# A change to a kernel

A Trainium2 kernel in raw Bass. Each change is traced through the code before it is run; then its result is given, and at the end why.

## The inputs

From the reference program:

~~~python
D_MODEL = 2048
BATCH = 1
SEQ = 512
DEPTH = 1
DEC_BATCH = 1
DEC_SEQ = 64
PAST_LEN = 512
CHUNK = 64
HEAD_DIM = 64
N_HEADS_A = D_MODEL // (2 * HEAD_DIM)
N_KV_A = max(1, N_HEADS_A // 8)
Q_PER_KV = N_HEADS_A // N_KV_A
N_HEADS_B = D_MODEL // (2 * HEAD_DIM)
WINDOW = 128
WIN_CHUNKS = WINDOW // CHUNK
ROPE_THETA = 10000.0
D_FF = 4 * D_MODEL
D_PLE = 256
Q_BLOCK = 128
LN_EPS = 1e-5
ATTN_SCALE = HEAD_DIM ** -0.5
D_A = N_HEADS_A * HEAD_DIM
D_KV_A = N_KV_A * HEAD_DIM
D_B = N_HEADS_B * HEAD_DIM
D_MIX = D_A + D_B
D_IN = D_A + 2 * D_KV_A + 3 * D_B + N_HEADS_B
SPLITS = (D_A, D_A + D_KV_A, D_A + 2 * D_KV_A, D_A + 2 * D_KV_A + D_B,
          D_A + 2 * D_KV_A + 2 * D_B, D_A + 2 * D_KV_A + 3 * D_B)
DEEPNORM_ALPHA = (2.0 * DEPTH) ** 0.25
DEEPNORM_BETA = (8.0 * DEPTH) ** -0.25
kernel_name = "hybrid_swa_sink_fox_stream_step"
_drawn_inputs = setup_inputs
def setup_inputs(seed: int = 0) -> dict:
    key = jax.random.key(seed)
    ks = jax.random.split(key, 24)
    n = jax.random.normal
    f32 = jnp.float32
    swa_len = min(WINDOW, PAST_LEN)
    return {
        "x_prompt": n(ks[0], (BATCH, SEQ, D_MODEL), f32),
        "x_sample": n(ks[1], (DEC_BATCH, DEC_SEQ, D_MODEL), f32),
        "p_prompt": n(ks[2], (DEPTH, BATCH, SEQ, D_PLE), f32),
        "p_sample": n(ks[3], (DEPTH, DEC_BATCH, DEC_SEQ, D_PLE), f32),
        "cache_swa_k": n(ks[4], (DEPTH, DEC_BATCH, swa_len, N_KV_A, HEAD_DIM), f32),
        "cache_swa_v": n(ks[5], (DEPTH, DEC_BATCH, swa_len, N_KV_A, HEAD_DIM), f32),
        "cache_fox_k": n(ks[6], (DEPTH, DEC_BATCH, PAST_LEN, N_HEADS_B, HEAD_DIM), f32),
        "cache_fox_v": n(ks[7], (DEPTH, DEC_BATCH, PAST_LEN, N_HEADS_B, HEAD_DIM), f32),
        "cache_fox_logf": jax.nn.log_sigmoid(3.0 + n(ks[8], (DEPTH, DEC_BATCH, PAST_LEN, N_HEADS_B), f32)),
        "ln0_g": 1.0 + 0.02 * n(ks[9], (D_MODEL,), f32),
        "ln0_b": 0.02 * n(ks[10], (D_MODEL,), f32),
        "w_in": n(ks[11], (DEPTH, D_MODEL, D_IN), f32) * D_MODEL ** -0.5,
        "b_f": 3.0 + 0.5 * n(ks[12], (DEPTH, N_HEADS_B), f32),
        "sinks": n(ks[13], (DEPTH, N_HEADS_A), f32),
        "w_o": n(ks[14], (DEPTH, D_MIX, D_MODEL), f32) * (D_MIX ** -0.5 * DEEPNORM_BETA),
        "ln1_g": 1.0 + 0.02 * n(ks[15], (DEPTH, D_MODEL), f32),
        "ln1_b": 0.02 * n(ks[16], (DEPTH, D_MODEL), f32),
        "w_up": n(ks[17], (DEPTH, D_MODEL, D_FF), f32) * D_MODEL ** -0.5,
        "w_down": n(ks[18], (DEPTH, D_FF, D_MODEL), f32) * (D_FF ** -0.5 * DEEPNORM_BETA),
        "ln2_g": 1.0 + 0.02 * n(ks[19], (DEPTH, D_MODEL), f32),
        "ln2_b": 0.02 * n(ks[20], (DEPTH, D_MODEL), f32),
        "w_pg": n(ks[21], (DEPTH, D_MODEL, D_MODEL), f32) * D_MODEL ** -0.5,
        "b_pg": 0.02 * n(ks[22], (DEPTH, D_MODEL), f32),
        "w_pe": n(ks[23], (DEPTH, D_PLE, D_MODEL), f32) * D_PLE ** -0.5,
    }
def setup_inputs(seed=0):
    import zlib
    import numpy as np
    out = dict(_drawn_inputs(seed))
    spreads = {}
    factors = {'cache_fox_logf': 64.0,
     'ln0_g': 2.766,
     'sinks': 44.536,
     'ln1_g': 2.931,
     'ln1_b': 3.098,
     'ln2_g': 9.548,
     'ln2_b': 9.408,
     'b_pg': 64.0,
     'cache_fox_k': 3.13,
     'cache_fox_v': 4.035,
     'ln0_b': 4.527}
    for name, (base, spread) in spreads.items():
        noise = np.random.default_rng([zlib.crc32(name.encode()), seed]).standard_normal(out[name].shape)
        drawn = base * np.exp(spread * noise) if base else spread * noise
        out[name] = __import__('jax').numpy.asarray(drawn.astype(out[name].dtype))
    for name, factor in factors.items():
        out[name] = (out[name] * factor).astype(out[name].dtype)
    return out
~~~

## The kernel

This version passes the check below. Parts that the changes do not touch are left out, as marked.

~~~python
import concourse.bass as bass
from concourse import mybir
from contextlib import ExitStack
D = 2048
PROMPT, SAMPLE = 512, 64
TOK = PROMPT + SAMPLE
HALF = TOK // 2
KT = D // 128
PAST = 512
WIN = 128
PAD = 16
PAIRS = 8
# ... lines 13 to 16 left out
NEG = -(2.0 ** 100)
# ... lines 18 to 20 left out
U_FOX = U_QA + 2 * PAIRS
U_O = U_FOX + 6 * PAIRS
# ... lines 23 to 29 left out
T_FOX = T_QA + PAIRS
T_O = T_FOX + 3 * PAIRS
# ... lines 32 to 80 left out
F_ALL = TOK + PAST
F_HI = F_X
F_LO = F_HI + F_ALL
F_NHI = F_LO + F_ALL
# ... lines 85 to 91 stand in the diff
LAST_SLOTS = {4: [0], 5: [1, 2], **{c: [c - 3] for c in range(6, 13)}, 13: [10, 11], 14: [12, 13]}
LAST_READY = 10
def lin(const, i, step):
    return const if i is None else i * step + const
class Chain:
    def __init__(self, eng, sem):
        self.eng, self.sem, self.n, self.i, self.step, self.start = eng, sem, 0, None, 0, 0
# ... lines 99 to 129 left out
LN_PARTS = ((0, ROWS_0, 0, 3), (0, ROWS_0, 3, 5), (1, ROWS_1, 0, 3), (1, ROWS_1, 3, 6), (2, ROWS_0, 0, 5))
def ln_tokens(p):
    L, rows, a, b = LN_PARTS[p]
    return rows[a][0], rows[b - 1][0] + rows[b - 1][1]
# ... lines 134 to 139 left out
def tokens_of(h):
    return slice(0, TOK) if h is None else slice(HALF * h, HALF * h + HALF)
def step_of(s):
    return (s % 2, s // 2)
def span(kind, j):
    head, qt = step_of(j)
    if kind == "swa":
        keys = 128 if qt == 0 else 256 if qt < 4 else WIN + SAMPLE
        return 512 * (j % 2) + (SINK_A if head == 0 else SINK_B - keys), 1 + keys
    return (512 * (j % 2), 128 * (qt + 1)) if qt < 4 else (0, PAST + SAMPLE)
def turn_width(kind, qt):
    if kind == "swa":
        return 128 if qt == 0 else 256 if qt < 4 else 128
    return 128 * (qt + 1) if qt < 4 else 5 * SAMPLE
def build(nc, t):
# ... lines 155 to 158 left out
    with outer:
        def sb(name, shape, dt=f32, scope=outer):
            return scope.enter_context(nc.sbuf_tensor(name, shape, dt))
        def sem(name):
            return outer.enter_context(nc.semaphore(name))
# ... lines 164 to 206 left out
        tri_f = sb("tri_f", [128, 128], f32, early)
        swa = ExitStack()
        sums = sb("sums", [128, 2, TOK], f32, swa)
# ... lines 210 to 223 stand in the diff
        z_t = sb("z_t", [128, TOK], f32, swa)
        rot = sb("rot", [128, TOK], f32, swa)
        rot2 = sb("rot2", [128, TOK], f32, swa)
# ... lines 227 to 230 left out
        swa.close()
        fox = ExitStack()
        fq1 = sb("fq1", [128, 2, TOK], f32r, fox)
# ... lines 234 to 245 stand in the diff
        mlp = ExitStack()
        t_f = sb("t_f", [128, 8, 4, 2, HALF], f32, mlp)
        mlp.close()
# ... lines 249 to 274 left out
        hid_saved_at = nc.dram_tensor("hid_operands", [7, 128, 2, FF_PAIRS, HALF], f32, kind="Internal").ap()
        h_at = nc.dram_tensor("h_rows", [128, KT, TOK], f32, kind="Internal").ap()
# ... lines 277 to 305 left out
        masks = sem("masks")
# ... lines 307 to 310 left out
        ident_landed, st_turned, st_taken = sem("ident_landed"), sem("st_turned"), sem("st_taken")
        va_out = sem("va_out")
        ln_mul, ln_h, ln_scaled = sem("ln_mul"), sem("ln_h"), sem("ln_scaled")
        x_hi_done, x_ready = sem("x_hi_done"), sem("x_ready")
        half_mul, half_h, half_hi, half_ready = sem("half_mul"), sem("half_h"), sem("half_hi"), sem("half_ready")
        half_done = sem("half_done")
# ... lines 317 to 322 stand in the diff
            "f_exp", "f_arg", "f_log", "f_w", "f_sum", "f_hi", "f_rows", "f_saved"))
        clogf_landed = sem("clogf_landed")
        scored = sem("scored")
        negmax = sem("negmax")
# ... lines 327 to 355 left out
        OP_KV = 4
        OP_FOX_A = OP_KV + 2 * PAIRS
        OP_FOX_P = OP_KV
# ... lines 359 to 363 left out
        def sink_col(pair, head, i, dp):
            if i is None:
                return sinks[:, 2 * pair + head:2 * pair + head + 1].to_broadcast([128, 2])
            return sinks[:, bass.ds(i * (2 * dp) + (2 * pair + head), 1)].to_broadcast([128, 2])
        def sink_places(head):
            at = (SINK_A, SINK_B)[head]
# ... lines 370 to 392 left out
        def staging(x):
            return x[:, 0:7, HALF:TOK]
        def late_staging(v, part):
# ... lines 396 to 402 stand in the diff
        @block.sync
        def _(sp):
            sp.dma_start(ident_f[:, :], t["ident"]).then_inc(ident_landed, 16)
# ... lines 406 to 458 left out
        @block.tensor
        def _(pe):
            def products(dst, hi, lo, xh, xl, first, last, begin=False, parts=(0, 1)):
                ins = None
                for a, (w, x) in enumerate(((hi, xh), (hi, xl), (lo, xh))):
# ... lines 464 to 469 left out
            def tile(n, u, i=None, dn=0, du=0, x_gen=None, between=None, c0=0, free=None):
                wait_freed(pe, n - 2 if free is None else free, i, dn)
                for c in range(KT):
# ... lines 473 to 479 left out
                    cut = slice(128 * (c % 8), 128 * (c % 8) + 128)
# ... lines 481 to 483 left out
            def half_tile(n, u):
                wait_freed(pe, n - 2)
                for h in range(2):
                    for c in range(KT):
# ... lines 488 to 490 left out
                        cut = slice(128 * (c % 8), 128 * (c % 8) + 128)
# ... lines 492 to 494 left out
            def half_quad(n, u, L, x_gen, widths=(128,) * 4, between=None):
# ... lines 496 to 498 left out
                for c, h in half_order():
# ... lines 500 to 509 left out
                    for j, width in enumerate(widths):
# ... lines 511 to 516 left out
            def quad(n, u, x_gen, widths=(128,) * 4):
# ... lines 518 to 520 left out
                for c in range(KT):
# ... lines 522 to 525 left out
                    for j, width in enumerate(widths):
# ... lines 527 to 531 left out
            def block_product(dst, hi, lo, bh, bl, first, last):
                for a, (w, b) in enumerate(((hi, bh), (hi, bl), (lo, bh))):
                    ins = nc.tensor.matmul(dst, w, b, start=first and a == 0, stop=last and a == 2, skip_group_check=True)
                return ins
            def up_operand(s, k):
                if s in TEMP:
                    return t_r[:, k, TEMP[s], 0, :], t_r[:, k, TEMP[s], 1, :]
                kt, cut = {P1: (k, slice(0, HALF)), P2: (8 + k, slice(0, HALF)), P3: (8 + k, slice(HALF, TOK))}[s]
# ... lines 540 to 583 left out
            def product(g):
# ... lines 585 to 588 left out
                if n < UPS:
                    up_free(n, s)
                    for k in range(8):
                        if n == 0 and s == P6:
                            pe.wait_ge(temp_ready, k + 1)
                        cut = slice(128 * k, 128 * k + 128)
                        ins = block_product(dst, o_hi[slot][:, cut], o_lo[slot][:, cut], *up_operand(s, k),
                                            fresh and k == 0, k == 7)
                else:
# ... lines 598 to 601 left out
                    for r in range(2):
                        for k in range(4):
                            cut = slice(512 * r + 128 * k, 512 * r + 128 * k + 128)
# ... lines 605 to 618 left out
            def ln_turn(start, stop):
                pe.wait_ge(ident_landed, 16)
                for i in range(start, stop):
# ... lines 622 to 627 left out
                    for k in range(4):
                        ins = nc.tensor.transpose(stat_bank(i)[0:n, 128 * k:128 * k + 128],
                                                  acc[:, 4 * q + k, first:first + n], ident_f[:, :])
                    ins.then_inc(st_turned, 1)
            def ln_shift(src):
                for h in range(2):
                    ins = nc.tensor.matmul(misc_halves(0)[:, h, :], mean_w[:, 0:1].to_broadcast([128, 128]), halves(src)[:, h, :], start=True, stop=True)
                ins.then_inc(ln_shifted, 1)
            def ln_sums(p):
                pe.wait_ge(last_s1 if p == 2 else ln_s1, 1 if p == 2 else 1 + KT)
                pe.wait_ge(last_s2 if p == 2 else ln_s2, 1 if p == 2 else 1 + KT)
                L, rows, a, b = LN_PARTS[p]
                for k, (first, n) in enumerate(rows[a:b]):
                    for m, sum_ in enumerate((S1, S2)):
# ... lines 642 to 644 left out
            def ln_broadcast(p, eye):
                L, rows, a, b = LN_PARTS[p]
                for what in range(2):
                    pe.wait_ge((ln_var, ln_rstd)[what], p + 1)
                    for tt in range(a, b):
                        first, n = rows[tt][0] - rows[a][0], rows[tt][1]
                        v = mv[0:n, tt, 0:1] if what == 0 else lnv[0:n, 3, tt:tt + 1]
                        ins = nc.tensor.matmul(ln_bank(p, what)[:, first:first + n], v.to_broadcast([n, 128]), eye[0:n, 0:n],
                                               start=True, stop=True)
                    ins.then_inc(ln_spread, 1)
            def attend(kind, j, pair, i=None, dp=0):
                g0, dg = STEPS * pair, STEPS * dp
                q1, k1, k2 = (sq1, sk1, sk2) if kind == "swa" else (fq1, fk1, fk2)
                p, pt = (s_p, s_pt) if kind == "swa" else (f_p, f_pt)
                if j < STEPS:
                    head, qt = step_of(j)
                    if j == 0:
# ... lines 662 to 674 stand in the diff
                        if mask is not None:
                            m, mw = mask
                            last = nc.tensor.matmul(scores_ps[:, at + width - mw:at + width], ident_r[:, :], m,
                                                    start=False, stop=True)
                        return last
                    at = 512 * (j % 2)
# ... lines 681 to 689 stand in the diff
                    else:
                        if qt < 4:
                            ins = score(at, 128 * (qt + 1), k1, k2, 0, (tri_r[:, :], 128))
                        else:
                            score(0, PAST, fc1, fc2, 0)
                            ins = score(512, SAMPLE, k1, k2, PROMPT, (tri_r[:, 64:128], SAMPLE))
                    ins.then_inc(scored, 1)
                if 3 <= j <= STEPS + 2:
                    s = j - 3
                    head, qt = step_of(s)
                    pe.wait_ge(normed, lin(g0 + s + 1, i, dg))
                    pe.wait_ge(turn_out, lin(g0 + s + 1, i, dg))
                    if qt == 4 and i is not None:
                        settle(pe)
                    cols_ = key_cols(kind, qt, head)
                    for k, col in enumerate(cols_):
                        if qt < 4:
# ... lines 707 to 712 left out
                if j >= 5 and j % 2 == 1:
                    s = j - 4
                    qt = step_of(s)[1]
                    pe.wait_ge(turn_out, lin(g0 + s + 2, i, dg))
                    if qt == 4:
                        pe.wait_ge(exp_done, lin(g0 + STEPS + 2, i, dg))
                    if qt == 4 and kind == "fox":
                        pe.wait_ge(cv_landed, lin(16 * (pair - PAIRS) + 16, i, 16 * dp))
                    width = 128 if qt < 4 else SAMPLE
                    dst = out_ps[:, 128 * qt:128 * qt + 128] if qt < 4 else scores_ps[:, 512 - SAMPLE:512]
                    vals = value_tiles(kind, qt)
                    for k, (vt, at) in enumerate(vals):
                        keys = SAMPLE if qt == 4 and k == len(vals) - 1 else 128
                        for head in range(2):
                            rows = slice(64 * head, 64 * head + 64)
                            ins = nc.tensor.matmul(dst[rows], vt[0:keys, at, rows],
                                                   pt[0:keys, head, width * k:width * k + width],
# ... lines 730 to 732 left out
            def key_cols(kind, qt, head):
                if kind == "swa":
                    first = 1 - head
                    return [first] if qt == 0 else [first, first + 128]
                return [128 * k for k in range(qt + 1)]
            def value_tiles(kind, qt):
                if kind == "swa":
                    return [(sv, 0)] if qt == 0 else [(sv, qt - 1), (sv, qt)] if qt < 4 else [(sv, 5), (sv, 4)]
                return [(fv, k) for k in range(qt + 1)] if qt < 4 else [(c_v, k) for k in range(4)] + [(fv, 4)]
# ... lines 742 to 747 left out
            ln_broadcast(0, ident_f)
            ln_turn(16, 20)
            def second_spread(c, h):
                if (c, h) == (6, 0):
                    ln_broadcast(1, ident_f)
            half_quad(T_KV, U_KV, 0, 0, (128, 128, 16, 128), between=second_spread)
            def swa_between(c, pair, i=None, dp=0):
                if pair:
                    swa_rest(c, pair - 1, i, dp)
                if c == SWA_FIRST:
                    pe.wait_ge(op_dve, lin(OP_KV + 2 * pair + 2, i, 2 * dp))
                if c >= SWA_FIRST:
                    attend("swa", SWA_SLOTS[c], pair, i, dp)
            def swa_rest(c, pair, i=None, dp=0):
                if SWA_SLOTS.get(KT + c, SLOTS) < SLOTS:
                    attend("swa", SWA_SLOTS[KT + c], pair, i, dp)
            def swa_keys_ready():
# ... lines 765 to 772 stand in the diff
                    pe.wait_ge(va_out, 1)
                    turn_values(va_t).then_inc(va_turned, 1)
                if c == SWA_FIRST:
                    swa_keys_ready()
# ... lines 777 to 781 left out
            def fox_between(c, q, i=None, dp=0, slots=FOX_SLOTS):
                pair = PAIRS + q
                if c == 2:
                    wait_freed(pe, T_FOX + 3 * q, i, 3 * dp)
                    pe.wait_ge(exp_done, lin(STEPS * pair + 2, i, STEPS * dp))
                    pe.wait_ge(out_free, lin(2 * pair + 1, i, 2 * dp))
                    turn_values(v_t).then_inc(v_turned, 1)
                if c == min(slots):
# ... lines 790 to 793 left out
                    pe.wait_ge(zeroed_p, ZERO_ALL)
                for j in slots.get(c, ()):
                    attend("fox", j, pair, i, dp)
# ... lines 797 to 800 left out
            tile(T_FOX, U_FOX, between=lambda c: swa_between(c, PAIRS - 1))
            tile(T_FOX + 1, U_FOX + 2, between=lambda c: swa_rest(c, PAIRS - 1))
# ... lines 803 to 848 left out
            for u in range(4):
                slot = ring_slot(U_PE + u)
                pe.wait_ge(w_split, RING + U_PE + u + 1)
                for j in range(4):
# ... lines 853 to 855 left out
                    for k in range(2):
                        cut = slice(512 * k + 128 * j, 512 * k + 128 * j + 128)
# ... lines 858 to 871 left out
        @block.scalar
        def _(act):
            def copy(out, in_, scale=1.0, func=ACT.Copy):
                return nc.scalar.activation(out, in_, func, scale=scale)
            def split(u, i, du):
# ... lines 877 to 880 left out
                copy(w_hi[:, ring_slot(u), :], w_raw[:, ring_slot(u), :]).then_inc(w_hi_done, 1)
# ... lines 882 to 886 left out
            def ln_root(p):
                L, rows, a, b = LN_PARTS[p]
# ... lines 889 to 892 left out
            def ln_mean(p):
                act.wait_ge(ln_spread, 2 * p + 1)
                a, b = ln_tokens(p)
                copy(MEANS[LN_PARTS[p][0]][:, a:b], ln_bank(p, 0)).then_inc(ln_mu, 1)
            def ln_apply_halves(L, u, between):
                for c, h in half_order():
# ... lines 899 to 907 left out
                    copy(x_hi[:, c, at], acc[:, c, at]).then_inc(half_hi if half else x_hi_done, 1)
                    if L == 0 and half:
                        ahead.upto(u + min(1 + c // 2, 3))
            def ln_apply(L, gen, u, first=0, last=KT):
                for c in range(first, last):
# ... lines 913 to 919 left out
                    copy(x_hi[:, c, :], acc[:, c, :]).then_inc(x_hi_done, 1)
            def attend(kind, j, pair, i=None, dp=0):
                g0, dg = STEPS * pair, STEPS * dp
                p, pt = (s_p, s_pt) if kind == "swa" else (f_p, f_pt)
                if j < STEPS:
                    head, qt = step_of(j)
                    act.wait_ge(negmax, lin(g0 + j + 1, i, dg))
                    act.wait_ge(turned, lin(g0 + 2 + max(0, j - 3), i, dg))
                    at, width = span(kind, j)
# ... lines 929 to 931 left out
                if 3 <= j <= STEPS + 2:
                    s = j - 3
                    head, qt = step_of(s)
                    act.wait_ge(turned, lin(g0 + s + 3, i, dg))
                    act.wait_ge(weighed, lin(g0 + s + 1, i, dg))
                    width = turn_width(kind, qt)
                    copy(pt[:, s % 2, 0:width], turn_ps[:, 0:width]).then_inc(turn_out, 1)
                if j in (12, 14):
                    act.wait_ge(weighed, lin(g0 + 2 + (8 if j == 12 else 10), i, dg))
                    kt = lin(pair, i, dp)
                    dst = feature_tile(acc, kt)
                    if j == 12:
                        copy(dst[:, 0:PROMPT], out_ps[:, :]).then_inc(out_free, 1)
                    else:
                        copy(dst[:, PROMPT:TOK], scores_ps[:, 512 - SAMPLE:512]).then_inc(out_free, 1)
                        if kind == "swa" and (i is not None or pair < PAIRS - 1):
                            sinks_in(pair + 1, i, dp)
            def sinks_in(pair, i=None, dp=0):
                copy(sink_places(0), sink_col(pair, 0, i, dp))
                copy(sink_places(1), sink_col(pair, 1, i, dp)).then_inc(sinks_set, 1)
            act.sem_inc(exp_done, 2)
# ... lines 953 to 959 stand in the diff
            ln_root(0)
            ln_mean(0)
            ahead.upto(0)
            def second_first(c, h):
# ... lines 964 to 967 left out
                if h is None:
                    for dst, name in FURTHER[c - LEAD::KT - LEAD]:
                        act.dma_start(dst, t[name]).then_inc(consts, 16)
            act.wait_ge(cols_landed, 16)
            ln_apply_halves(0, U_KV, second_first)
# ... lines 973 to 979 stand in the diff
            window(sk1, ck_t, (CACHE_COL, CACHE_COL + WIN))
            act.wait_ge(tile_done, 1)
            copy(halves(z_t[:, :]), tile_ps(T_KV)).then_inc(z_ready, 1)
            act.wait_ge(tile_done, 2)
            copy(halves(va_t[:, :]), tile_ps(T_KV + 1)).then_inc(va_out, 1)
            ahead.upto(U_KV + 9)
            def query_tile(att, i=None, dp=0):
                act.wait_ge(tile_done, lin(T_QA + att + 1, i, dp))
                act.wait_ge(turned_z, lin(5 * att + 5, i, 5 * dp))
                copy(halves(z_t[:, :]), tile_ps(T_QA + att)).then_inc(z_ready, 1)
# ... lines 990 to 995 left out
            copy(sv[:, 0:4, :], scores_ps[:, 0:512].rearrange("p (a b) -> p a b", a=4)).then_inc(sv_ready, 1)
            copy(sv[0:64, 4, :], scores_ps[0:64, 512:640]).then_inc(sv_ready, 1)
# ... lines 998 to 1003 left out
            window(sq1, rot, (0, TOK))
            def gates(k):
                if k == 39:
                    act.wait_ge(f_sum, 1)
                    copy(f_tmp.bitcast(f32r)[:, F_HI:F_HI + TOK + PAST], f_tmp[:, F_SUM:F_SUM + TOK + PAST]).then_inc(f_hi, 1)
            def swa_part(c, att, i=None, dp=0):
# ... lines 1010 to 1013 left out
                if c == QUERY_HI_AT and att:
                    act.wait_ge(rot_ready, lin(att + 2, i, dp))
                    act.wait_ge(scored, lin(STEPS * att, i, STEPS * dp))
                    window(sq1, rot, (0, TOK))
# ... lines 1018 to 1034 left out
            def own(dst, src, n, scale=1.0):
                copy(dst[0:64, 0, 0:n], src[0], scale).then_inc(op_act, 1)
                copy(dst[64:128, 1, 0:n], src[1], scale).then_inc(op_act, 1)
            def fox_queries(att, i=None, dp=0):
                act.wait_ge(tile_done, lin(T_FOX + 3 * att + 3, i, 3 * dp))
                ps = tile_ps(T_FOX + 3 * att + 2)
                copy(halves(fq1[0:64, 0, :]), ps[0:64], SCALE).then_inc(op_act, 1)
                copy(halves(fq1[64:128, 1, :]), ps[64:128], SCALE).then_inc(op_act, 1)
            def fox_values(att, i=None, dp=0):
                act.wait_ge(v_turned, lin(att + 1, i, dp))
                copy(fv[:, 0:4, :], scores_ps[:, 0:512].rearrange("p (a b) -> p a b", a=4)).then_inc(fv_ready, 1)
                copy(fv[0:64, 4, :], scores_ps[0:64, 512:640]).then_inc(fv_ready, 1)
            def operand_high(c):
# ... lines 1048 to 1052 left out
                copy(x_hi[:, c, :], acc[:, c, :]).then_inc(x_hi_done, 1)
            def fox_pair(q, att, i=None, dp=0):
                for c in range(3 * KT):
# ... lines 1056 to 1060 left out
                    if att is None and c <= max(SWA_SLOTS):
                        swa_part(c, PAIRS - 1)
                    if att is not None:
# ... lines 1064 to 1067 left out
                        for j in FOX_SLOTS.get(c, ()) if c != 46 else (SLOTS,):
                            attend("fox", j, PAIRS + att, i, dp)
                    if q is not None:
                        if c == 17:
# ... lines 1072 to 1074 left out
                            copy(halves(v_t[:, :]), tile_ps(T_FOX + 3 * q)).then_inc(tile_free[(T_FOX + 3 * q) % 2], 1)
                        if c == 33:
# ... lines 1077 to 1079 left out
                            copy(halves(k_t[:, :]), tile_ps(T_FOX + 3 * q + 1))\
                                .then_inc(tile_free[(T_FOX + 3 * q + 1) % 2], 1)
                            wait_freed(act, T_FOX + 3 * q + 1, i, 3 * dp)
                            own(fk1, (k_t[0:64, :], k_t[64:128, :]), TOK)
                        if c == 34:
                            act.wait_ge(ck_landed, lin(16 * q + 16, i, 16 * dp))
                            own(fc1, (c_t[0:64, :], c_t[64:128, :]), PAST)
# ... lines 1087 to 1097 left out
            for k in range(KT):
# ... lines 1099 to 1104 left out
                for j in LAST_SLOTS.get(k, ()):
                    attend("fox", j, 2 * PAIRS - 1)
            attend("fox", SLOTS, 2 * PAIRS - 1)
# ... lines 1108 to 1125 left out
            def temps_hi(k):
                act.wait_ge(temp_made, 4 * k + 4)
                copy(t_r[:, k, :, 0, :], t_f[:, k, :, 1, :]).then_inc(temp_hi, 1)
# ... lines 1129 to 1132 left out
            def operand_hi(g):
# ... lines 1134 to 1138 left out
                copy(o_hi[g % 3][:, :], raw[n % 2][SOURCE[s]][:, :]).then_inc(op_hi_done, 1)
            def take(n, s):
# ... lines 1141 to 1146 left out
                copy(hidden_blk(n)[:, k, :], bank_of(n, s)).then_inc(evac[s], 1)
# ... lines 1148 to 1177 left out
            def operands_hi(v):
# ... lines 1179 to 1190 left out
                if v == 0:
                    act.wait_ge(ln_mul, 2 * KT)
                    copy(stage_r[:, :, :], f_blk[:, 1:8, :]).then_inc(f_hi_done, 1)
# ... lines 1194 to 1198 left out
                copy(staging(x_hi), f_blk[:, 1:8, :]).then_inc(f_hi_done, 1)
# ... lines 1200 to 1264 left out
            for n in range(UPS, BATCHES):
                for k in range(7):
                    down_slot(n, k)
                    if 7 * n + k == PRODUCTS - 20:
                        act.wait_ge(p_landed, 16)
                        copy(p_hi[:, :, :], p_raw[:, :, :]).then_inc(p_hi_done, 1)
# ... lines 1271 to 1273 left out
            for n in range(T_PE, T_PE + KT):
                ahead.upto(U_PE + (n - T_PE) // 4 + 2)
                act.wait_ge(tile_done, n + 1)
                copy(halves(pe_out(n - T_PE)), tile_ps(n)).then_inc(tile_free[n % 2], 1)
# ... lines 1278 to 1296 left out
        def _(dve):
# ... lines 1298 to 1331 left out
            def ln_spreads(p, bst, count):
                L, rows, a, b = LN_PARTS[p]
# ... lines 1334 to 1339 left out
            def ln_moments(p):
                L, rows, a, b = LN_PARTS[p]
# ... lines 1342 to 1349 left out
            def ln_root(p):
                L, rows, a, b = LN_PARTS[p]
# ... lines 1352 to 1359 left out
                V.scalar_tensor_tensor(out, work, 1.5, out, ALU.add, ALU.mult).then_inc(ln_rstd, 1)
# ... lines 1361 to 1365 left out
            def ln_apply_halves(L, gen, u, between):
                order = half_order()
                lag = 2 if L else 1
                for m in range(len(order) + lag):
                    if m < len(order):
# ... lines 1371 to 1376 left out
                        V.tensor_tensor(acc[:, c, at], acc[:, c, at], ROOTS[L][:, at], ALU.mult).then_inc(half_mul if half else ln_mul, 1)
# ... lines 1378 to 1386 left out
            def ln_apply(L, gen, u):
                dve.wait_ge(ln_mu, 2 * L + 1)
                for c in range(KT + 2):
                    if c < KT:
                        chain.add(V.tensor_tensor(acc[:, c, :], acc[:, c, :], MEANS[L], ALU.subtract))
                        chain.wait()
                        V.tensor_tensor(acc[:, c, :], acc[:, c, :], ROOTS[L], ALU.mult).then_inc(ln_mul, 1)
# ... lines 1394 to 1443 left out
            def lows(pairs, count, i=None, dc=0):
                for (dst, src, hi, scale), k in zip(pairs, range(len(pairs))):
                    dve.wait_ge(op_act, lin(count + k + 1, i, dc))
                    ins = V.scalar_tensor_tensor(dst, src, scale, hi, ALU.mult, ALU.subtract).then_inc(op_dve, 1)
# ... lines 1448 to 1451 left out
            def turn(r, part, i=None, dr=0):
                out = rot if r else k_rot
                if part == 0:
# ... lines 1455 to 1457 left out
                    if r > 1:
                        dve.wait_ge(op_dve, lin(OP_KV + 2 * r - 2, i, 2 * dr))
                    V.tensor_tensor(out[:, :], z_t[:, :], cos_t[:, :], ALU.mult).then_inc(turned_z, 1)
                    return
                a, b = ((0, 32), (32, 0), (64, 96), (96, 64))[part - 1]
                V.tensor_tensor(rot2[a:a + 32, :], z_t[b:b + 32, :], sin_t[b:b + 32, :], ALU.mult).then_inc(turned_z, 1)
# ... lines 1464 to 1484 left out
            V.scalar_tensor_tensor(row(F_X), row(F_D), -1.0, row(F_D), ALU.mult, ALU.max).then_inc(f_arg, 1)
# ... lines 1486 to 1494 left out
            def gates(k):
# ... lines 1496 to 1539 left out
                if k == 42:
                    V.tensor_scalar(rounded(F_NHI), row(F_HI, F_ALL), -1.0, None, ALU.mult).then_inc(f_rows, 1)
                if k == 44:
                    dve.wait_ge(f_rows, 2)
                    V.tensor_scalar(rounded(F_NLO), row(F_LO, F_ALL), -1.0, None, ALU.mult).then_inc(f_rows, 1)
# ... lines 1545 to 1627 left out
            def residual(dst, n, i=None, dn=0):
                dve.wait_ge(tile_done, lin(n + 1, i, dn))
                d = feature_tile(acc, lin(n - T_O, i, dn)) if dst is None else dst
                if dst is None:
                    V.scalar_tensor_tensor(halves(d), halves(d), ALPHA, tile_ps(n), ALU.mult, ALU.add).then_inc(tile_free[n % 2], 1)
# ... lines 1633 to 1748 left out
            def take_down(n, s):
# ... lines 1750 to 1762 left out
                for b, h in parts:
                    dst = tiles[:, b, h]
                    if (b, h) in scaled:
                        ins = V.scalar_tensor_tensor(dst, dst, ALPHA, bank_of(n, s), ALU.mult, ALU.add)
# ... lines 1767 to 1895 left out
            def gate_tile(n, u):
# ... lines 1897 to 1900 left out
                chain.add(V.tensor_tensor(g, g, pe_out(kt), ALU.mult))
# ... lines 1902 to 1907 left out
        @block.gpsimd
        def _(pool):
            P = nc.gpsimd
# ... lines 1911 to 1914 left out
            def duplicate(dst, n, parts, count, i=None, dc=0):
                for k, (d, s) in enumerate(parts):
                    pool.wait_ge(op_act, lin(count + k + 1, i, dc))
                    if k or count:
                        pool.wait_ge(op_pool, lin(pool_count(count) + k, i, dc))
                    if i is not None:
                        settle(pool)
                    P.tensor_copy(d, s).then_inc(op_pool, 1)
# ... lines 1923 to 1931 stand in the diff
            cc = slice(CACHE_COL, CACHE_COL + WIN)
            duplicate(sk1, WIN, [(sk1[64:128, 0, cc], sk1[0:64, 0, cc]), (sk1[0:64, 1, cc], sk1[64:128, 1, cc])], 0)
            lanes_free(op_pool, 2)
            pool.wait_ge(x_ready, 2 + KT)
            pool.wait_ge(h0_saved, 64)
            pool.dma_start(f_row(F_C, PAST), t["clogf"]).then_inc(clogf_landed, 16)
            kk = slice(0, TOK)
            duplicate(sk1, TOK, [(sk1[64:128, 0, kk], sk1[0:64, 0, kk]), (sk1[0:64, 1, kk], sk1[64:128, 1, kk])], 2)
            lanes_free(op_pool, OP_KV)
            pool.wait_ge(rot_ready, 1)
            pool.wait_ge(va_out, 1)
            for new, cached, name in ((k_rot, ck_t, "swa_k"), (va_t, cv_t, "swa_v")):
# ... lines 1944 to 1949 stand in the diff
                pool.dma_start(t["rows_q"][:, k, :], f_row(q, TOK)).then_inc(f_saved, 16)
                pool.dma_start(t["rows_k"][:, k, :], f_row(kk_, TOK)).then_inc(f_saved, 16)
# ... lines 1952 to 1957 stand in the diff
                    lanes_free(zeroed_p, first + k + 1)
            def other_halves(m):
                return m[64:128, 0, :].bitcast(f32), m[0:64, 1, :].bitcast(f32)
            pool.wait_ge(op_dve, OP_KV + 2 * PAIRS)
            zeros(ZERO_SWA, (*other_halves(fk2), *other_halves(fc2)))
            def fox_pair(q, att, i=None, dp=0):
# ... lines 1964 to 1966 left out
                if att is not None:
                    duplicate(fq2, TOK, [(fq2[0:64, 0, :], fq1[0:64, 0, :]), (fq2[64:128, 1, :], fq1[64:128, 1, :])],
                              OP_FOX_A + 6 * att + 4, i, df)
                    pool.wait_ge(weighed, lin(2 + STEPS * (PAIRS + att), i, STEPS * dp))
# ... lines 1971 to 1984 left out
                pool.wait_ge(scored, lin(STEPS * (PAIRS + q), i, STEPS * dp))
                if i is not None:
                    settle(pool)
                if q == 0:
                    pool.wait_ge(out_free, 1 + 2 * PAIRS)
                    pool.wait_ge(weighed, 2 + STEPS * PAIRS)
                    zeros(ZERO_SWA + 4, other_halves(fq2))
                for dst, name in ((fq2, "rows_q"), (fk2, "rows_k"), (fc2, "rows_c")):
                    for head, at in ((0, 64), (1, 0)):
                        pool.dma_start(dst[at:at + 4, head, :].bitcast(f32),
                                       dram(t[name], 2 * q + head, 1, 2 * dp).rearrange("o r c -> (o r) c"))\
# ... lines 1996 to 2000 left out
                duplicate(fk1, TOK, [(fk1[64:128, 0, :], fk1[0:64, 0, :]), (fk1[0:64, 1, :], fk1[64:128, 1, :])],
                          OP_FOX_A + 6 * q, i, df)
                duplicate(fc1, PAST, [(fc1[64:128, 0, :], fc1[0:64, 0, :]), (fc1[0:64, 1, :], fc1[64:128, 1, :])],
# ... lines 2004 to 2010 left out
            lanes_free(op_pool, OP_FOX_P + 6 * PAIRS)
# ... lines 2012 to 2019 left out
            def hidden_out(v):
# ... lines 2021 to 2029 left out
                for hl, x in enumerate((staging(x_hi), staging(x_lo))):
# ... lines 2031 to 2066 left out
            for k, s in enumerate(ORDER):
# ... lines 2068 to 2078 left out
            pool.wait_ge(v_out, 16 * PAIRS)
            pool.wait_ge(k_out, 16 * PAIRS)
            pool.wait_ge(y_out, 16 * KT)
def constants():
# ... lines 2083 to 2086 left out
    cos, sin = np.cos(ang).astype(np.float32), np.sin(ang).astype(np.float32)
# ... lines 2088 to 2090 left out
    return {
        "ident": np.eye(128, dtype=np.float32),
        "cos": np.concatenate([cos] * 4), "sin": np.concatenate([-sin, sin] * 2),
        "swap": np.eye(128, dtype=np.float32)[(r // 64) * 64 + (r % 64 + 32) % 64],
        "tri": np.where(r[None, :] > r[:, None], NEG, 0.0).astype(np.float32),
        "win": np.where(out_of_window, NEG, 0.0).astype(np.float32),
    }
def kernel(x_prompt, x_sample, p_prompt, p_sample, cache_swa_k, cache_swa_v, cache_fox_k, cache_fox_v, cache_fox_logf,
           ln0_g, ln0_b, w_in, b_f, sinks, w_o, ln1_g, ln1_b, w_up, w_down, ln2_g, ln2_b, w_pg, b_pg, w_pe):
# ... lines 2100 to 2112 left out
    qa, ka, va, qb, kb, vb = (wi[:, a:b] for a, b in ((0, 1024), (1024, 1152), (1152, 1280), (1280, 2304), (2304, 3328), (3328, 4352)))
    qa = qa.reshape(D, 2, 8, 64).transpose(0, 2, 1, 3).reshape(D, 1024)
    fox = np.stack([units(vb).reshape(8, 2, 128, 1024), units(kb).reshape(8, 2, 128, 1024), units(qb).reshape(8, 2, 128, 1024)], 1)
# ... lines 2116 to 2122 left out
    parts = [quads(first), units(qa[:, 128:]), fox.reshape(48, 128, 1024), duo, units(wo[:, 256:]), up[0]]
# ... lines 2124 to 2132 left out
    data = {
# ... lines 2134 to 2137 left out
        "sinks": np.broadcast_to(arr(sinks)[0].reshape(2, 8).T.reshape(1, 16), (128, 16)),
# ... lines 2139 to 2142 left out
        "ck": arr(cache_fox_k)[0, 0].reshape(PAST, 8, 128).transpose(1, 2, 0),
# ... lines 2144 to 2152 left out
    data = {f"in_{k}": np.ascontiguousarray(v) for k, v in data.items()}
# ... lines 2154 to 2159 left out
    def rows(a, lo, hi):
# ... lines 2161 to 2170 left out
~~~

## The check

Each version is built for the chip and then run in the instruction-level simulator with its race detector on. The run must end, and the outputs must be finite and agree with the reference within bounds. A version can fail by a data race, a semaphore race, a deadlock, NaN or inf, wrong values, a read of memory that it has not written, or a refusal by the build. The simulator fills memory that was never written with NaN and refuses most reads of bytes that still belong to an earlier tile. The race detector takes semaphore waits and drains, with what follows from them, as order. Queue order serves between TensorE's matmuls and transposes, except in the row-tile case below; on another engine it does not order a compute instruction's write after an earlier compute instruction's read, whatever the distance. It also counts as data races, when nothing orders them, two engines on one PSUM bank and 32-partition quadrant, reads included; two matmuls from different row tiles of one tiling mode into one bank and quadrant; and two Pool instructions in which different Q7 cores both read or both write the same 16 partitions, the cores being counted from each operand's start partition. A wait on an engine's compute instruction covers its earlier compute instructions. Most reads of SBUF or PSUM bytes last written under another tensor's name are refused, padding included.

## Change 1, to the kernel above

~~~diff
--- before.py
+++ after.py
@@ -85,7 +85,7 @@
 F_NLO = F_SUM + F_ALL
 F_C = F_NLO + F_ALL
 F_ONE = F_C + PAST
-N_CONSTS = 9
+N_CONSTS = 8
 CACHE_COL = TOK
 P_COLS = PAST + SAMPLE
 SINK_A, SINK_B = 1, 258
@@ -210,14 +210,13 @@
         S1, S2 = sums[:, 0, :], sums[:, 1, :]
         swa.close()
         sq1 = sb("sq1", [128, 2, TOK], f32r, swa)
-        win_r = sb("win_r", [128, 256], f32r, swa)
+        sq2 = sb("sq2", [128, 2, TOK], f32r, swa)
         sinks = sb("sinks", [128, 2 * PAIRS], f32, swa)
         sk1 = sb("sk1", [128, 2, TOK + WIN], f32r, swa)
         sk2 = sb("sk2", [128, 2, TOK + WIN], f32r, swa)
         sv = sb("sv", [128, 6, 128], f32, swa)
         cos_t = sb("cos_t", [128, TOK], f32, swa)
         sin_t = sb("sin_t", [128, TOK], f32, swa)
-        win_f = sb("win_f", [128, 256], f32, swa)
         ident_f = sb("ident_f", [128, 128], f32, swa)
         bst0 = sb("bst0", [128, 5, 24], f32, swa)
         bf = sb("bf", [16, 1], f32, swa)
@@ -234,12 +233,12 @@
         fq2 = sb("fq2", [128, 2, TOK], f32r, fox)
         fv = sb("fv", [128, 5, 128], f32, fox)
         f_p = sb("f_p", [128, 4, P_COLS], f32, fox)
+        fk1 = sb("fk1", [128, 2, TOK], f32r, fox)
+        fc1 = sb("fc1", [128, 2, PAST], f32r, fox)
         v_t = sb("v_t", [128, TOK], f32, fox)
         k_t = sb("k_t", [128, TOK], f32, fox)
         c_t = sb("c_t", [128, PAST], f32, fox)
-        fk1 = sb("fk1", [128, 2, TOK], f32r, fox)
         fk2 = sb("fk2", [128, 2, TOK], f32r, fox)
-        fc1 = sb("fc1", [128, 2, PAST], f32r, fox)
         fc2 = sb("fc2", [128, 2, PAST], f32r, fox)
         fox.close()
         early.close()
@@ -317,6 +316,7 @@
         last_cent, last_sq, last_s1, last_s2 = sem("last_cent"), sem("last_sq"), sem("last_s1"), sem("last_s2")
         z_ready, turned_z, rot_ready = sem("z_ready"), sem("turned_z"), sem("rot_ready")
         op_act, op_dve, op_pool = sem("op_act"), sem("op_dve"), sem("op_pool")
+        window_rows, second_ready = sem("window_rows"), sem("second_ready")
         va_ready, va_turned, sv_ready = sem("va_ready"), sem("va_turned"), sem("sv_ready")
         kv_out = sem("kv_out")
         f_exp, f_arg, f_log, f_w, f_sum, f_hi, f_rows, f_saved = (sem(n) for n in (
@@ -396,7 +396,7 @@
             region = dop[:, REGION[{(LATE, 0): P1, (LATE, 1): P2, (LATE + 1, 0): P3, (LATE + 1, 1): P4}[v, part]], :, 4:8, :]
             return (0, 4, region[:, 0, 0:4, :]), (4, 3, region[:, 1, 0:3, :])
         block = outer.enter_context(nc.Block())
-        ZERO_SWA, ZERO_ALL = 2, 2 + 6
+        ZERO_SWA, ZERO_ALL = 4, 4 + 6
         f_tmp = acc[0:16, :, :].rearrange("p k t -> p (k t)")
         def f_row(col, n):
             return f_tmp[:, col:col + n]
@@ -662,13 +662,14 @@
                         pe.wait_ge(out_free, lin(2 * pair + 1, i, 2 * dp))
                         if kind == "swa":
                             pe.wait_ge(sinks_set, lin(pair + 1, i, dp))
+                            pe.wait_ge(second_ready, lin(2 * pair + 2, i, 2 * dp))
                     both = kind == "fox" and qt == 4
                     pe.wait_ge(exp_done, lin(g0 + j + (2 if both else 1), i, dg))
                     lhs = slice(128 * qt, 128 * qt + 128) if qt < 4 else slice(TOK - 128, TOK)
                     ins = None
                     def score(at, width, ka, kb, key, mask=None):
                         dst = scores_ps[:, at:at + width]
-                        qb = q1 if kind == "swa" else fq2
+                        qb = fq2 if kind == "fox" else sq2 if qt < 4 else sq1
                         nc.tensor.matmul(dst, q1[:, head, lhs], ka[:, head, key:key + width], start=True, stop=False)
                         last = nc.tensor.matmul(dst, qb[:, head, lhs], kb[:, head, key:key + width], start=False,
                                                 stop=mask is None)
@@ -681,9 +682,9 @@
                     if kind == "swa":
                         at = span(kind, j)[0] + (1 if head == 0 else 0)
                         if qt == 0:
-                            ins = score(at, 128, k1, k2, 0, (win_r[:, 128:256], 128))
+                            ins = score(at, 128, k1, k2, 0)
                         elif qt < 4:
-                            ins = score(at, 256, k1, k2, 128 * (qt - 1), (win_r[:, :], 256))
+                            ins = score(at, 256, k1, k2, 128 * (qt - 1))
                         else:
                             score(at, 128, k1, k2, CACHE_COL)
                             ins = score(at + WIN, SAMPLE, k1, k2, PROMPT)
@@ -765,8 +766,9 @@
                 pe.wait_ge(op_dve, OP_KV)
                 pe.wait_ge(op_pool, OP_KV)
                 pe.wait_ge(zeroed_p, ZERO_SWA)
+                pe.wait_ge(window_rows, 32)
                 pe.wait_ge(sv_ready, 2)
-                pe.wait_ge(masks, 3)
+                pe.wait_ge(masks, 2)
                 pe.wait_ge(consts, 16 * N_CONSTS)
             def first_between(c):
                 if c == 2:
@@ -953,7 +955,7 @@
             act.sem_inc(turn_out, 1)
             act.sem_inc(out_free, 1)
             act.dma_start(cols[:, :], t["cols"]).then_inc(cols_landed, 16)
-            FURTHER = ((cos_t[:, :], "cos"), (sin_t[:, :], "sin"), (win_f[:, :], "win"), (tri_f[:, :], "tri"), (sinks[:, :], "sinks"),
+            FURTHER = ((cos_t[:, :], "cos"), (sin_t[:, :], "sin"), (tri_f[:, :], "tri"), (sinks[:, :], "sinks"),
                        (bf[:, :], "bf"), (ck_t[:, :], "swa_ck"), (cv_t[:, :], "swa_cv_t"), (sv[:, 5, :], "swa_cv"))
             act.wait_ge(ident_landed, 16)
             act.wait_ge(zeroed_v, 2)
@@ -973,7 +975,6 @@
             act.wait_ge(consts, 16 * N_CONSTS)
             copy(ident_r[:, :], ident_f[:, :]).then_inc(masks, 1)
             copy(tri_r[:, :], tri_f[:, :]).then_inc(masks, 1)
-            copy(win_r[:, :], win_f[:, :]).then_inc(masks, 1)
             def window(dst, src, n):
                 copy(dst[0:64, 0, n[0]:n[1]], src[0:64, :], SCALE if dst is sq1 else 1.0).then_inc(op_act, 1)
                 copy(dst[64:128, 1, n[0]:n[1]], src[64:128, :], SCALE if dst is sq1 else 1.0).then_inc(op_act, 1)
@@ -1923,9 +1924,19 @@
             pool.sem_inc(turned, 2)
             pool.sem_inc(weighed, 2)
             pool.sem_inc(units_begun, 3)
-            for k, z in enumerate((sk2[64:128, 0, :].bitcast(f32), sk2[0:64, 1, :].bitcast(f32))):
+            for k, z in enumerate((sk2[64:128, 0, :].bitcast(f32), sk2[0:64, 1, :].bitcast(f32),
+                                 sq2[64:128, 0, :].bitcast(f32), sq2[0:64, 1, :].bitcast(f32))):
                 P.memset(z, 0.0).then_inc(zeroed_p, 1)
                 lanes_free(zeroed_p, k + 1)
+            pool.wait_ge(ident_landed, 16)
+            for head, at in ((0, 64), (1, 0)):
+                for b in range(PROMPT // 64):
+                    asked, held = at + (b + 1) % 4, at + b % 4
+                    block = slice(64 * b, 64 * b + 64)
+                    P.tensor_scalar(sq2[at:at + 4, head, block], ident_f[at:at + 4, asked:asked + 1].to_broadcast([4, 64]),
+                                    1.0, None, ALU.mult).then_inc(window_rows, 1)
+                    P.tensor_scalar(sk2[at:at + 4, head, block], ident_f[at:at + 4, held:held + 1].to_broadcast([4, 64]),
+                                    NEG, None, ALU.mult).then_inc(window_rows, 1)
             for q in range(4):
                 pool.wait_ge(ln_h, 4 * q + 4)
                 pool.dma_start(h_at[:, 4 * q:4 * q + 4, :], acc[:, 4 * q:4 * q + 4, :]).then_inc(h0_saved, 16)
@@ -1944,6 +1955,12 @@
                 pool.dma_start(t[name + "_p"], new[:, PROMPT - WIN:PROMPT]).then_inc(kv_out, 16)
                 pool.dma_start(t[name + "_s"][:, 0:WIN - SAMPLE], cached[:, SAMPLE:WIN]).then_inc(kv_out, 16)
                 pool.dma_start(t[name + "_s"][:, WIN - SAMPLE:WIN], new[:, PROMPT:TOK]).then_inc(kv_out, 16)
+            def second_queries(pair):
+                for k, rows in enumerate((slice(0, 64), slice(64, 128))):
+                    pool.wait_ge(op_act, OP_KV + 2 * pair + k + 1)
+                    P.tensor_copy(sq2[rows, k, :], sq1[rows, k, 0:TOK]).then_inc(second_ready, 1)
+            for pair in range(3):
+                second_queries(pair)
             pool.wait_ge(f_rows, 4)
             pool.dma_start(t["logf"], f_row(F_G, TOK)).then_inc(f_saved, 16)
             for k, (q, kk_, cc_) in enumerate(((F_HI, F_ONE, F_ONE), (F_LO, F_ONE, F_ONE), (F_ONE, F_NHI, F_NHI), (F_ONE, F_NLO, F_NLO))):
@@ -1952,6 +1969,8 @@
                 pool.dma_start(t["rows_c"][:, k, :], f_row(cc_ if cc_ == F_ONE else cc_ + TOK, PAST)).then_inc(f_saved, 16)
             pool.wait_ge(kv_out, 96)
             pool.wait_ge(f_saved, 16 * 13)
+            for pair in range(3, PAIRS):
+                second_queries(pair)
             def zeros(first, parts):
                 for k, z in enumerate(parts):
                     P.memset(z, 0.0).then_inc(zeroed_p, 1)
~~~

### Trace

**Step 1. Hunks in order.**
- `N_CONSTS` goes from 9 to 8.
- In the SBUF `swa` stack, `win_r` (1024 B) and `win_f` (1024 B) leave and `sq2` [128,2,576] f32r (4608 B) enters after `sq1`.
- In the `fox` stack, `fk1` and `fc1` move ahead of `v_t`, `k_t`, `c_t`.
- Semaphores `window_rows` and `second_ready` are new. `ZERO_SWA, ZERO_ALL` become 4, 10.
- PE waits `second_ready`; the swa second operand becomes `sq2` for `qt < 4`; the mask matmuls go; `window_rows` 32 is waited; the `masks` wait drops to 2.
- ACT drops the `win` load and its cast.
- Pool memsets two halves of `sq2`, writes 32 small rows, and copies `sq1` highs into `sq2` for each pair.

**Step 2. Does the new product give the same mask?** `asked = at + (b+1) % 4` and `held = at + b % 4`. The source column `ident_f[at:at+4, asked]` is one-hot over four partitions, so query block b carries 1 in row (b+1)%4 and key block kb carries NEG in row kb%4. A pair is masked when kb ≡ b+1 mod 4.

- qt=0: query blocks 0,1 and key blocks 0,1. Block 0 loses key block 1; block 1 would lose block 2, which is absent.
- qt=2: query blocks 4,5 and keys 128..383, blocks 2..5. Block 4 loses 5; block 5 loses 2 (2 ≡ 6).
- qt=3: blocks 6,7 and keys 4..7. Block 6 loses 7; block 7 loses 4.

That is "own chunk and two before", matching `WIN_CHUNKS = 2`. `out_of_window` itself is left out, but the unmasked sample step over 128 cached plus 64 own keys agrees with whole-chunk masking. The products are 1·NEG or zero, so the masked sum is about -2^100 and finite.

**Step 3. Is the low-order part kept?** Formerly `sq1` met `sk2`, whose other half was zero, so only `sq1`'s own half (the highs) counted. Now `sq2[rows, k]` holds the same highs, and its other half is zero apart from the four rows. For qt=4 `sq1` is used; its keys are `CACHE_COL` and `PROMPT` columns, where `sk2`'s other half stays zero because the rows cover only columns 0..511. The values agree.

**Step 4. Who writes every byte of `sq2` before the first read?** Memsets write [64:128, 0] and [0:64, 1]; `second_queries` writes [0:64, 0] and [64:128, 1], over all 576 columns. PE waits `zeroed_p` 4, `window_rows` 32 (2 heads × 8 blocks × 2 = 32), and `second_ready` 2 for pair 0. All bytes are written under the name `sq2`.

**Step 5. Memset then row write on Pool.** The Trainium skill's GPSIMD page says consecutive Pool instructions are no barrier between Q7 cores. After each memset stands `lanes_free(zeroed_p, k + 1)`; its body is left out, but its arguments are a count wait on the memset just issued. The row writes start at 64 or 0, as the memsets do, so each 16-partition group keeps its core counted from the operand start. The 32 writes name distinct blocks. The following Pool computations, `duplicate` and `second_queries`, also start at 0 or 64. No printed 128-partition Pool instruction intervenes. GpSimd touches only SBUF, and the output is f32r through `tensor_scalar` with a mult immediate, with the same argument form as on DVE.

**Step 6. `second_ready` protocol.** `op_act` reaches 4 after the two key windows, then grows by 2 per pair. Pair 0 waits 5 and 6, pair 3 waits 11 and 12, pair 7 waits 19 and 20. Could ACT overwrite `sq1` while Pool reads it? For pair p, ACT waits `scored` 10p; the first score of pair p-1 waited `second_ready` 2p, so Pool's read is ordered. Could Pool overwrite `sq2` under PE? Pool's `op_act` wait follows an ACT copy that followed `scored` 10p, so PE's reads are ordered too. DVE's lows write the other half of `sq1`, which Pool does not read. Only Pool increments either new semaphore.

**Step 7. Does Pool's program order make a cycle?** Pairs 0 to 2 precede `f_rows` 4. DVE makes the last `f_rows` at gate slot 44, and at 16 slots a tile that falls in the third query interval. Pair 2's window needs `rot_ready` 4 and `scored` 20, hence `second_ready` 4, which Pool has given. Pair 3 is asked for after that. `kv_out` and `f_saved` are DMA completions with no dependence on pair 3. The later `op_dve` 20 wait already came after pair 7, so blocking at `op_act` 20 adds no new dependence. Waits on `f_saved` by other engines are unseen.

**Step 8. Counts.** `FURTHER` now has cos, sin, tri, sinks, bf, ck, cv, sv: 8. `masks` gets two increments. `zeroed_p`: 4 + 4 (`fk2`, `fc2`) + 2 (`fq2`) = 10.

**Step 9. Relocation, from the stack base.** New swa: `sq1` 0, `sq2` 4608, `sinks` 9216, `sk1` 9280, `sk2` 14912, `sv` 20544, `cos_t` 23616, `sin_t` 25920, `ident_f` 28224, `bst0` 28736, `bf` 29216, `z_t` 29248, `rot` 31552, `rot2` 33856 to 36160. New fox: `fq2` 4608, `fv` 9216, `f_p` 11776, `fk1` 20992, `fc1` 25600, `v_t` 29696, `k_t` 32000, `c_t` 34304, `fk2` 36352, `fc2` 40960 to 45056. The fox total is unchanged, and `t_f` alone takes 73728 B, so the 2560 B of growth need no sum.

**Step 10. Lifetimes over those overlaps.**
- `v_t` falls on `z_t` and `rot`. ACT writes it from the finished tile T_FOX, and inside that tile PE waited `op_dve` 20, which follows the last reads of `z_t` and `rot` by DVE and ACT.
- `fk1` falls on `sv`, which PE reads up to slot 13 of pair 7. ACT writes `fk1` at c=33 after reading tile T_FOX+1, during which `swa_rest` issues those slots. With the old order `v_t` would have met `sv` earlier; the move avoids that.
- `fc1` covers `sin_t`, `ident_f` and part of `z_t`, at c=34, later still.
- `fq2` over `sq2`: Pool waits `scored` 80 before writing.
- `fk2` zeroing starts past `rot2`, after `op_dve` 20 and `kv_out` 96. What lines 227 to 230 place there is unseen, as is the wait ahead of the `c_t` load, which now lands on `rot2`.
- `sums` ends at 4608, so the early memset of `sq2` does not meet it.

**Step 11. PE flags.** Without a mask `stop=mask is None` closes the group on the second matmul; both matmuls use the full 128 rows, so no row-tile conflict arises.

**Step 12. Weighing.** No fault is found. The residual risk lies in the unseen `c_t` wait and the unseen swa tensors under `fk2`. The riskiest new access is Pool rewriting `sq2` while PE scores; `pool.wait_ge(op_act, OP_KV + 2 * pair + k + 1)`, behind ACT's `act.wait_ge(scored, lin(STEPS * att, ...))`, closes it. The forecast is a pass.

Verdict before the run: it passes the check (chance of passing: 82 in 100).

### Result

The version passed the check. It also gave the right result on a Trainium2 chip.

## Why change 1 passed

A near version read memory that it had not written, or went out of bounds:

~~~text
RuntimeError: Attempt to read data for sbuf tensor sv (id: 49) accessed memory that's potentially conflicting with
  - v_t (line 161, 
~~~

From that version to this one:

~~~diff
--- before.py
+++ after.py
@@ -234,10 +234,10 @@
         fv = sb("fv", [128, 5, 128], f32, fox)
         f_p = sb("f_p", [128, 4, P_COLS], f32, fox)
+        fk1 = sb("fk1", [128, 2, TOK], f32r, fox)
+        fc1 = sb("fc1", [128, 2, PAST], f32r, fox)
         v_t = sb("v_t", [128, TOK], f32, fox)
         k_t = sb("k_t", [128, TOK], f32, fox)
         c_t = sb("c_t", [128, PAST], f32, fox)
-        fk1 = sb("fk1", [128, 2, TOK], f32r, fox)
         fk2 = sb("fk2", [128, 2, TOK], f32r, fox)
-        fc1 = sb("fc1", [128, 2, PAST], f32r, fox)
         fc2 = sb("fc2", [128, 2, PAST], f32r, fox)
         fox.close()
~~~

The easiest break is the space that `swa` and `fox` share. `sq2` (4608 B) replaces `win_r` (1024 B) ahead of `sv`, so `sv` moves from 16960 to 20544..23616, counted from the common stack base. In the old order of `fox`, `v_t` stands at 20992..23296, inside `sv`. ACT writes `v_t` at `if c == 17:`, from tile T_FOX, while `swa_rest(c, PAIRS - 1)` in tile T_FOX+1 still sends the last swa pair's value products, which read `sv`. The near version's message names `sv` and `v_t`, and the two versions differ only in the order of `fox`.

With `fk1` and `fc1` ahead, `v_t` starts at 29696, over `z_t` and `rot`, whose last uses precede `op_dve` 20, waited inside tile T_FOX. `fk1` now takes 20992..25600 and is first written at `if c == 33:`, after the copy out of tile T_FOX+1. `f_p` covers the first 448 bytes of `sv`; `out_free` 17 holds the first fox score until swa's outputs are taken.

In the kernel before the change `sv` ended at 20032, below `v_t`; of `fox` only `f_p` lay over it. The rule comes from the check and the message: most reads of bytes that another tensor now holds are refused.

The rewrite of `sq2` is held by `op_act`, behind `scored`.

The trace in hindsight. The forecast was right. Step 10 decided it: it placed `fk1` on `sv` and saw that the old order would put `v_t` there, which the near version's message confirms. Step 10 leaves out `f_p`, which covers `sv` from 20544 to 20992; the wait on `out_free` closes that. Steps 5 (`lanes_free`), 7 (gate slots to tiles) and 10 (the `c_t` load, the unseen swa tensors) rested on left-out lines. The pass settles the doubts over `c_t`, those tensors and a cycle on Pool for this program. The right result on the chip agrees.

To carry over. When a tensor is added to one of two scopes that share space, recompute the offsets of everything after it, and check each tensor of the later scope against the last read of the bytes it now covers, above all where the scopes' work overlaps in time.
